# A change to a kernel

A Trainium2 kernel in Tile. Each change is traced through the code before it is run; then its result is given, and at the end why.

## The inputs

From the reference program:

~~~python
D_MODEL = 1024
BATCH = 1
SEQ = 256
DEPTH = 2
DEC_BATCH = 1
DEC_SEQ = 1024
PAST_LEN = 256
GRID_W = 64
HEAD_DIM = 64
CHUNK = 128
A_WIDTH = D_MODEL // 2
A_GROUPS = 4
A_GROUP_CH = A_WIDTH // A_GROUPS
B_HEADS = (D_MODEL // 2) // HEAD_DIM
B_KV_HEADS = B_HEADS // 4
C_HEADS = D_MODEL // HEAD_DIM
NA_MAX_ROWS = 8
NA_COLS = 16
D_FF = ((8 * D_MODEL // 3 + 255) // 256) * 256
ROPE_BASE = 10000.0
EPS = 1e-6
Q_BLOCK = 128
N_EVEN = (DEPTH + 1) // 2
N_ODD = DEPTH // 2
EVEN_SPLITS = (A_WIDTH, 2 * A_WIDTH, 2 * A_WIDTH + B_HEADS * HEAD_DIM, 2 * A_WIDTH + (B_HEADS + B_KV_HEADS) * HEAD_DIM)
EVEN_IN = 2 * A_WIDTH + (B_HEADS + 2 * B_KV_HEADS) * HEAD_DIM
ODD_IN = 3 * C_HEADS * HEAD_DIM
NEG = -1e30
kernel_name = 'hybrid_gmlp_gqa_natten_prefix_dit_step'
_drawn_inputs = setup_inputs
def setup_inputs(seed: int = 0) -> dict:
    key = jax.random.key(seed)
    ks = iter(jax.random.split(key, 32))
    def nrm(shape, scale):
        return jax.random.normal(next(ks), shape, jnp.float32) * scale
    def gain(shape):
        return 1.0 + nrm(shape, 0.01)
    d = D_MODEL
    return {
        'x_prompt': nrm((BATCH, SEQ, d), 1.0),
        'x_sample': nrm((DEC_BATCH, DEC_SEQ, d), 1.0),
        'cache_attn_k': nrm((DEC_BATCH, N_EVEN, PAST_LEN, B_KV_HEADS, HEAD_DIM), 1.0),
        'cache_attn_v': nrm((DEC_BATCH, N_EVEN, PAST_LEN, B_KV_HEADS, HEAD_DIM), 1.0),
        'cache_na_k': nrm((DEC_BATCH, N_ODD, PAST_LEN, C_HEADS, HEAD_DIM), 1.0),
        'cache_na_v': nrm((DEC_BATCH, N_ODD, PAST_LEN, C_HEADS, HEAD_DIM), 1.0),
        'c': nrm((DEC_BATCH, d), 1.0),
        'c_ctx': nrm((d,), 1.0),
        'mod_w': nrm((DEPTH, d, 6 * d), 0.5 * d ** -0.5),
        'mod_b': nrm((DEPTH, 6 * d), 0.01),
        'norm_mix_pre': gain((DEPTH, d)),
        'norm_mix_post': gain((DEPTH, d)),
        'norm_ffn_pre': gain((DEPTH, d)),
        'norm_ffn_post': gain((DEPTH, d)),
        'even_w_in': nrm((N_EVEN, d, EVEN_IN), d ** -0.5),
        'even_w_out': nrm((N_EVEN, d, d), d ** -0.5),
        'sgu_w': nrm((N_EVEN, A_GROUPS, CHUNK, CHUNK), CHUNK ** -0.5),
        'sgu_b': gain((N_EVEN, A_GROUPS, CHUNK)),
        'sgu_norm': gain((N_EVEN, A_WIDTH)),
        'q_norm': gain((N_EVEN, HEAD_DIM)),
        'k_norm': gain((N_EVEN, HEAD_DIM)),
        'odd_w_in': nrm((N_ODD, d, ODD_IN), d ** -0.5),
        'odd_w_out': nrm((N_ODD, d, d), d ** -0.5),
        'na_rpb': nrm((N_ODD, C_HEADS, 2 * NA_MAX_ROWS - 1, 2 * NA_COLS - 1), 0.02),
        'ffn_w_in': nrm((DEPTH, d, 2 * D_FF), d ** -0.5),
        'ffn_w_out': nrm((DEPTH, D_FF, d), D_FF ** -0.5),
    }
def setup_inputs(seed=0):
    import zlib
    import numpy as np
    out = dict(_drawn_inputs(seed))
    spreads = {}
    factors = {'cache_attn_k': 8.0,
     'cache_attn_v': 8.0,
     'norm_mix_pre': 5.597,
     'norm_mix_post': 8.0,
     'norm_ffn_pre': 8.0,
     'norm_ffn_post': 8.0,
     'sgu_b': 8.0,
     'sgu_norm': 8.0,
     'q_norm': 8.0,
     'k_norm': 5.868,
     'na_rpb': 196.133,
     'cache_na_k': 8.0,
     'cache_na_v': 8.0}
    for name, (base, spread) in spreads.items():
        noise = np.random.default_rng([zlib.crc32(name.encode()), seed]).standard_normal(out[name].shape)
        drawn = base * np.exp(spread * noise) if base else spread * noise
        out[name] = __import__('jax').numpy.asarray(drawn.astype(out[name].dtype))
    for name, factor in factors.items():
        out[name] = (out[name] * factor).astype(out[name].dtype)
    return out
~~~

## The kernel

This version passes the check below. Parts that the changes do not touch are left out, as marked.

~~~python
# ... lines 1 to 3 stand in the diff
import concourse.tile as tile
from concourse import mybir
from concourse._compat import with_exitstack
from concourse.masks import make_identity
F32 = mybir.dt.float32
F32R = mybir.dt.float32r
BF16 = mybir.dt.bfloat16
AF = mybir.ActivationFunctionType
ALU = mybir.AluOpType
AX = mybir.AxisListType
P = 128
D = 1024
KT = D // P
NP_TOK = 256
NL = 1024
TOK = NP_TOK + NL
# ... lines 20 to 25 left out
U_KV, U_Q, U_V, U_U, U_O0, U_F0 = 0, 2, 6, 10, 14, 22
U_I1 = U_F0 + 3 * MT
U_O1 = U_I1 + 24
U_F1 = U_O1 + 8
# ... lines 30 to 33 left out
def trunk_kernel(ctx: ExitStack, tc: tile.TileContext, A: dict, O: dict):
    nc = tc.nc
    PE, ACT, DVE, POOL, SP = nc.tensor, nc.scalar, nc.vector, nc.gpsimd, nc.sync
    sb = ctx.enter_context(tc.tile_pool(name="sb", bufs=1))
    ps = ctx.enter_context(tc.tile_pool(name="ps", bufs=1, space=bass.MemoryType.PSUM))
    dr = ctx.enter_context(tc.tile_pool(name="dr", bufs=1, space=bass.MemoryType.DRAM))
# ... lines 40 to 43 left out
    def tile_of(tag, bufs, slot):
        def make(shape, dt=F32):
# ... lines 46 to 51 left out
    s5 = tile_of("s5", 17, 5120)
    t2 = tile_of("t2", 5, 2048)
    def sm(n):
        return sb.tile([P, n], F32, tag=f"sm{n}", bufs=12 if n == 1 else 4, name=name("sm"))
    def bank(shape=(P, 512)):
        return ps.tile(list(shape), F32, tag="B", bufs=3, name=name("B"))
    def bank_c(shape=(P, 512)):
        return ps.tile(list(shape), F32, tag="C", bufs=1, name=name("C"))
    def bank2(shape=(P, 1024)):
        return ps.tile(list(shape), F32, tag="A", bufs=2, name=name("A"))
    def const(shape, dt=F32, n="c"):
        return sb.tile(list(shape), dt, name=name(n))
    ident = const([P, P])
# ... lines 65 to 69 left out
    hh = const([P, KT, TOK], F32R, "hh")
    hl = const([P, KT, TOK], F32R, "hl")
# ... lines 72 to 76 left out
    ACT.activation(cond, cond, AF.Silu, bias=zerob)
    gate_d = dr.tile([2, 2, 2, D], F32, name="gate_d")
    o_d = [dr.tile([KT, P, TOK], F32, name=f"o_d{l}") for l in range(2)]
    x_d = [dr.tile([TOK, D], F32, name=f"x_d{i}") for i in range(3)]
    def rows(t):
        return slice(t * P, (t + 1) * P)
# ... lines 83 to 88 left out
    def split(hi, lo, src, eng=None, hi_eng=None):
# ... lines 90 to 93 left out
        (eng or DVE).tensor_tensor(lo, src, f32(hi), op=ALU.subtract)
    def wload(i, make=None):
        r = raw([P, 1024])
        SP.dma_start(r, A["wall"][i])
        make = make or wt
# ... lines 99 to 101 left out
    def mm3_steps(out, terms, per=1000):
        n = len(terms)
        for i, (sh, sl, mh, ml) in enumerate(terms):
            PE.matmul(out, sh, mh, start=i == 0, stop=False)
            PE.matmul(out, sh, ml, start=False, stop=False)
            PE.matmul(out, sl, mh, start=False, stop=i == n - 1)
            if (i + 1) % per == 0 and i < n - 1:
                yield
    def mm3(out, terms):
        for _ in mm3_steps(out, terms):
            pass
    def rstd_of(ss, n, scale, eps=EPS):
        v, r = sm(n), sm(n)
# ... lines 115 to 139 stand in the diff
        for sv in range(2):
            part = 2 * g + sv
            if part in (2, 5):
                for jk in range(2):
                    j = 2 * sv + jk
                    SP.dma_start(
# ... lines 146 to 151 stand in the diff
        tv = tr.rearrange("p b (j r) -> p b j r", j=4)
        for sv in range(2):
            part = 2 * g + sv
            if part in (2, 5):
                continue
            w, what = part // 3, part % 3
            for r in range(2):
                src = tv[:, :, 2 * sv : 2 * sv + 2, r].rearrange("p b j -> p j b")
                dst = mods[:, l, w, r, 1 - what, :].rearrange("p (j b) -> p j b", b=4)
# ... lines 161 to 165 left out
    def sumsq(src, n=D):
        junk, ss = t2([P, n], BF16), sm(1)
        ACT.activation(junk, src, AF.Square, bias=zerob, accum_out=ss)
# ... lines 169 to 174 left out
    def prenorm_cols(t, xh, l, w, wide):
        if wide:
            tr = bank2((P, KT, P))
            trs = [tr[:, k, :] for k in range(KT)]
        else:
            trs = []
            for _ in range(2):
                tr = bank((P, 4, P))
# ... lines 183 to 194 left out
        POOL.tensor_tensor(g, g, gp, op=ALU.mult)
# ... lines 196 to 203 left out
        DVE.scalar_tensor_tensor(nx, y, rs, gate, op0=ALU.mult, op1=ALU.mult)
        DVE.tensor_tensor(nx, nx, xt, op=ALU.add)
# ... lines 206 to 209 left out
    def put_q(hi, lo, src, scale):
        if scale == 1.0:
            ACT.copy(hi, src)
            DVE.tensor_tensor(lo, src, f32(hi), op=ALU.subtract)
        else:
            ACT.activation(hi, src, AF.Copy, bias=0.0, scale=scale)
            DVE.scalar_tensor_tensor(lo, src, scale, f32(hi), op0=ALU.mult, op1=ALU.subtract)
    def halves(base):
        return slice(base, base + 64), slice(64 - base, 128 - base)
    def put_k(kh, kl, src, base):
        a, o = halves(base)
        ACT.copy(kh[a], src)
        h = f32(kh[a])
# ... lines 223 to 251 stand in the diff
            if used + n > 512:
                groups.append(cur)
                cur, used = [], 0
            cur.append((e, used))
            used += n
        groups.append(cur)
        ntot, done = len(entries), [0]
        def spread(grp):
            tr = bank()
            for (kt, nk, qs), at in grp:
                for i, (a, col) in enumerate(qs):
                    c0 = at + i * P
                    PE.transpose(tr[0:nk, c0 : c0 + P], ptiles[a][:, col : col + nk], ident)
            th, tl = t2([P, 512], F32R), t2([P, 512], F32R)
            runs = []
            for (kt, nk, qs), at in grp:
                w = P * len(qs)
                if runs and runs[-1][0] == nk:
                    runs[-1][2] = at + w
                else:
                    runs.append([nk, at, at + w])
            for nk, c0, c1 in runs:
# ... lines 274 to 279 stand in the diff
                v = vof(kt)[0:nk]
                first = done[0] == 0
# ... lines 282 to 321 stand in the diff
    SP.dma_start(gains, A["gqk"].to_broadcast([P, 10, 64]))
    DVE.tensor_scalar(gains[:, 2:], gains[:, 2:], 0.125, None, op0=ALU.mult)
    def head_norm(src, h0, nh, t, dst):
        n = nh * 64
        sq, qn = t2([P, n]), t2([P, n])
        ss = sm(nh)
        ACT.activation(sq, src, AF.Square, bias=zerob)
        DVE.tensor_reduce(ss, sq.rearrange("p (h d) -> p h d", d=64), axis=AX.X, op=ALU.add)
        rs = rstd_of(ss, nh, 1.0 / 64)
        q3 = qn.rearrange("p (h d) -> p h d", d=64)
        d3 = dst.rearrange("p (h d) -> p h d", d=64)
        DVE.tensor_tensor(q3, src.rearrange("p (h d) -> p h d", d=64), rs[:, :, None].to_broadcast([P, nh, 64]), op=ALU.mult)
        if t < 2:
            DVE.tensor_tensor(d3, q3, gains[:, h0 : h0 + nh, :], op=ALU.mult)
            return
        DVE.tensor_tensor(q3, q3, gains[:, h0 : h0 + nh, :], op=ALU.mult)
        POOL.tensor_tensor(d3, q3, rope[:, 0, t - 2, None, :].to_broadcast([P, nh, 64]), op=ALU.mult)
        qv = qn.rearrange("p (h a b c) -> p h a b c", a=2, b=2, c=16)
        ov = sq.rearrange("p (h a b c) -> p h a b c", a=2, b=2, c=16)
        sv = rope[:, 1, t - 2, :].rearrange("p (a b c) -> p a b c", a=2, b=2)
        for b in range(2):
            DVE.tensor_tensor(ov[:, :, :, b, :], qv[:, :, :, 1 - b, :], sv[:, None, :, b, :].to_broadcast([P, nh, 2, 16]), op=ALU.mult)
        DVE.tensor_tensor(dst, dst, sq, op=ALU.add)
    def in_proj_rows(acc, t, units, nk, n):
        terms = []
        for k in range(KT):
            h, l = units[k // nk]
            c = slice((k % nk) * n, (k % nk + 1) * n)
            terms.append((hh[:, k, rows(t)], hl[:, k, rows(t)], h[:, c], l[:, c]))
        mm3(acc, terms)
    kh0 = [s5([P, 1280], F32R) for _ in range(2)]
    kl0 = [s5([P, 1280], F32R) for _ in range(2)]
    v0 = [s5([P, 10, P], F32R) for _ in range(2)]
    kvp = s5([P, 2, 2, 256], F32R)
    vp = t2([P, 2, 2, P], F32R)
    kv_units = [wload(U_KV + i) for i in range(2)]
    st = {}
    def front_load(t):
        st["x", t] = x_load(A["x"][rows(t), :])
    def front_rows(t):
        st["xh", t] = prenorm_rows(st.pop(("x", t)))
    def front_cols(t):
        prenorm_cols(t, st.pop(("xh", t)), 0, 0, True)
    def front_kv(t):
        acc = bank((P, 256))
        st["acc", t] = acc
        in_proj_rows(acc, t, kv_units, 4, 256)
    def front_norm(t):
        acc = st.pop(("acc", t))
        kr = t2([P, P])
        head_norm(acc[:, 0:P], 0, 2, t, kr)
        vt = acc[:, P:].rearrange("p (g d) -> p g d", g=2)
        if t < 2:
            SP.dma_start(O["attn_k"][rows(t), :], kr)
            v32 = t2([P, P])
            DVE.tensor_copy(v32, acc[:, P:])
            SP.dma_start(O["attn_v"][rows(t), :], v32)
        for g in range(2):
            vd = vp[:, g, t, :] if t < 2 else v0[g][:, t - 2, :]
            split(vd[:, 0:64], vd[:, 64:128], vt[:, g, :])
        st["kr", t] = kr
    def front_keys(t):
        tr = bank_c((P, P))
        PE.transpose(tr, st.pop(("kr", t)), ident)
        for g in range(2):
            src = tr[64 * g : 64 * g + 64, :]
            if t < 2:
                put_k(kvp[:, g, 0, rows(t)], kvp[:, g, 1, rows(t)], src, 64 * g)
            else:
                put_k(kh0[g][:, rows(t - 2)], kl0[g][:, rows(t - 2)], src, 64 * g)
    pipeline(ORDER, (0, front_load), (1, front_rows), (3, front_kv), (2, front_cols), (4, front_keys), (3, front_norm))
    for g in range(2):
        ck = t2([P, 256])
        SP.dma_start(ck, A["ck0"][g])
        split(kh0[g][:, 1024:], kl0[g][:, 1024:], ck)
        cv = t2([P, 2, 64])
# ... lines 398 to 482 stand in the diff
        DVE.tensor_tensor(tmp, tmp, src, op=ALU.mult)
        ACT.activation(tmp, tmp, AF.Tanh, bias=zerob, scale=0.7978845608028654)
        DVE.scalar_tensor_tensor(dst, tmp, 1.0, src, op0=ALU.add, op1=ALU.mult)
    v_units = [wload(U_V + i) for i in range(4)]
    sgun = s5([P, 2, 512])
    SP.dma_start(sgun[:, 0], A["sgu_norm"].to_broadcast([P, 512]))
    SP.dma_start(sgun[:, 1], A["sgu_b"].to_broadcast([P, 512]))
    DVE.tensor_scalar(sgun[:, 1], sgun[:, 1], 0.5, None, op0=ALU.mult)
    swr = t2([P, 512])
    SP.dma_start(swr, A["sgu_wT"])
    sw = s5([P, 2, 512], F32R)
    ACT.activation(sw[:, 0], swr, AF.Copy, bias=0.0, scale=0.5)
# ... lines 495 to 500 stand in the diff
    def gate_norm(t):
        acc = st.pop(("acc", t))
        tmp, gv = t2([P, 512]), t2([P, 512])
        gelu(acc, gv, tmp)
        stats, mv = sm(6), sm(2)
        DVE.bn_stats(stats, gv)
        DVE.bn_aggr(mv, stats)
        rs = rstd_of(mv[:, 1:2], 1, 1.0, 4.0 * EPS)
        DVE.tensor_scalar(gv, gv, mv[:, 0:1], rs, op0=ALU.subtract, op1=ALU.mult)
        POOL.tensor_tensor(gv, gv, sgun[:, 0], op=ALU.mult)
        v = s5([P, 2, 512], F32R)
        split(v[:, 0], v[:, 1], gv, POOL)
        vn[t] = v
# ... lines 514 to 519 stand in the diff
        uh, ul = u_units[g]
        acc = bank((P, n))
        st["acc", item] = acc
        mm3(acc, [(uh[:, rows(k)], ul[:, rows(k)], hh[:, k, c0 : c0 + n], hl[:, k, c0 : c0 + n]) for k in range(KT)])
    def gate_mix(item):
        g, (c0, n) = item
        gc = slice(g * P, (g + 1) * P)
        acc = st.pop(("acc", item))
        mix = bank((P, n))
        for i in range(n // P):
            v = vn[c0 // P + i]
            mm3(mix[:, rows(i)], [(v[:, 0, gc], v[:, 1, gc], sw[:, 0, gc], sw[:, 1, gc])])
        tmp, gu = t2([P, n]), t2([P, n])
        gelu(acc, gu, tmp)
        DVE.tensor_tensor(
            tmp.rearrange("p (t q) -> p t q", q=P), mix.rearrange("p (t q) -> p t q", q=P),
            sgun[:, 1, gc][:, None, :].to_broadcast([P, n // P, P]), op=ALU.add,
        )
# ... lines 538 to 543 stand in the diff
        gate = {}
        def load(t):
            if t in (0, 2):
                gate[t] = gate_load(l, 0, 0 if t < 2 else 1)
            of = raw([P, KT, P])
            SP.dma_start(of, o_d[l][:, :, rows(t)].rearrange("k p t -> p k t"))
            oh, ol = s5([P, KT, P], F32R), s5([P, KT, P], F32R)
            split(oh, ol, of, POOL)
            st["o", t] = oh, ol
        def product(t):
# ... lines 554 to 557 left out
            for half, w in ((0, w0), (1, w1)):
                terms = []
# ... lines 560 to 567 left out
        def cols(t):
            prenorm_cols(t, st.pop(("xh", t)), l, 1, False)
        pipeline(ORDER, (0, load), (1, product), (2, cols), (1, norms))
    def ffn(l, ubase, xsrc, dsts, extra, tail):
        y = {t: s5([P, D]) for t in ORDER}
        units, gate = {}, {}
        def product(item):
# ... lines 575 to 581 stand in the diff
            st["acc", item] = acc
            mm3(acc[:, 0, 0:n], [(gh[:, rows(k)], gl[:, rows(k)], hh[:, k, cols], hl[:, k, cols]) for k in range(KT)])
            mm3(acc[:, 1, 0:n], [(uh[:, rows(k)], ul[:, rows(k)], hh[:, k, cols], hl[:, k, cols]) for k in range(KT)])
        def gating(item):
            m, (c0, n) = item
            acc = st.pop(("acc", item))
            s = t2([P, n])
# ... lines 589 to 593 left out
        def add(m, gu, i, t):
            oh, ol = units[m][2]
            for half in range(2):
                part = bank()
                hc = slice(half * 512, half * 512 + 512)
                mm3(part, [(gu[:, 0, rows(i)], gu[:, 1, rows(i)], oh[:, hc], ol[:, hc])])
                if m == 0:
                    DVE.tensor_copy(y[t][:, hc], part)
                else:
                    DVE.tensor_tensor(y[t][:, hc], y[t][:, hc], part, op=ALU.add)
        waiting = []
        def norms(t):
# ... lines 606 to 608 left out
            if l == 0:
                waiting.append((t, prenorm_rows(nx)))
        def cols():
            if waiting:
                t, xh = waiting.pop(0)
                prenorm_cols(t, xh, 1, 0, True)
        def output(item):
            m, (c0, n) = item
            gu = st.pop(("gu", item))
            for i in range(n // P):
                t = c0 // P + i
                add(m, gu, i, t)
                if m == MT - 1:
                    if len(waiting) > 1:
                        cols()
                    norms(t)
        pipeline([(m, c) for m in range(MT) for c in CH], (0, product), (1, output), (0, gating))
        while waiting:
# ... lines 627 to 635 stand in the diff
            staged["kvq"[i]] = s5([P, TOK])
        order = [(i, c) for c in CH for i in range(3)] if pair == 0 else [(i, c) for i in range(3) for c in CH]
        for i, (c0, n) in order:
            h, l = units[i]
            cols = slice(c0, c0 + n)
            acc = bank_c((P, n))
            yield from mm3_steps(acc, [(h[:, rows(k)], l[:, rows(k)], hh[:, k, cols], hl[:, k, cols]) for k in range(KT)], 2)
            ACT.copy(staged["kvq"[i]][:, cols], acc)
            yield
    staged = {}
    gen = in_proj_cols(0, staged)
# ... lines 647 to 653 stand in the diff
    finish(gen)
    for pair in range(8):
        kst, vst, qst = staged["k"], staged["v"], staged["q"]
        fc = slice(pair * P, (pair + 1) * P)
        kh1 = [s5([P, 1280], F32R) for _ in range(2)]
        kl1 = [s5([P, 1280], F32R) for _ in range(2)]
        v1 = [s5([P, 10, P], F32R) for _ in range(2)]
        q1 = [wt([P, NL], F32R) for _ in range(2)]
# ... lines 662 to 671 left out
        for i in range(2):
            tr = bank((P, 4, P))
# ... lines 674 to 678 left out
        tr = bank((P, 4, P))
# ... lines 680 to 684 left out
        for i in range(2):
            SP.dma_start(O["na_k"][rows(i), fc], kvrow[:, i, :])
            SP.dma_start(O["na_v"][rows(i), fc], kvrow[:, 2 + i, :])
        ost = s5([P, TOK])
        for j in range(2):
            b = 64 * j
            a, o = halves(b)
            pk = s5([P, 4, 256], F32R)
            put_k(pk[:, 0], pk[:, 1], kst[a, 0:256], b)
# ... lines 694 to 704 stand in the diff
        fill = filler(gen)
        for j in range(2):
            h, b = 2 * pair + j, 64 * j
            bt = s5([P, 14, 64])
            SP.dma_start(bt[0:64], A["rpbT"][h, :, 1:15, :])
            SP.dma_start(bt[64:128], A["rpbT"][h, :, 0:14, :])
            POOL.tensor_tensor(bt, bt, nmask[:, None, :].to_broadcast([P, 14, 64]), op=ALU.add)
            bi = s5([P, 9, 64])
# ... lines 713 to 717 left out
            for qq in range(4):
                ent = {}
                for a in range(2):
                    tq = 2 * qq + a
                    r0, nr = ((0 if tq < 2 else 8), 8) if tq in WIN else (2 * tq - 4, 9)
                    for r in range(0, nr, 2):
# ... lines 724 to 769 stand in the diff
def _units_m(w):
    return w.reshape(KT, P, -1, P).transpose(2, 1, 0, 3).reshape(-1, P, 1024)
def _rope_tables():
    nf = 16
    t = np.arange(NL)
    freqs = (10000.0 ** (-np.arange(nf, dtype=np.float32) / nf)).astype(np.float32)
    ang = [(pos.astype(np.float32)[:, None] * freqs[None, :]).astype(np.float32) for pos in (t // 64, t % 64)]
    cos, sin = [np.cos(a).astype(np.float32) for a in ang], [np.sin(a).astype(np.float32) for a in ang]
    c = np.concatenate([cos[0], cos[0], cos[1], cos[1]], axis=1)
    s = np.concatenate([-sin[0], sin[0], -sin[1], sin[1]], axis=1)
    return np.stack([c, s]).reshape(2, 8, P, 64).transpose(2, 0, 1, 3)
def layout(i):
    i = {k: np.asarray(v) for k, v in i.items()}
    z = {}
    z["x"] = np.concatenate([i["x_prompt"][0], i["x_sample"][0]])
    z["cT"] = np.stack([i["c_ctx"], i["c"][0]]).reshape(2, KT, P).transpose(2, 1, 0)
    z["mod_w"] = i["mod_w"]
    z["mod_b"] = np.repeat(i["mod_b"].reshape(2, 3, 4, 512), 32, axis=2)
    pre = np.stack([i["norm_mix_pre"], i["norm_ffn_pre"]], axis=1)
# ... lines 789 to 795 stand in the diff
        g, up = _units_m(i["ffn_w_in"][l][:, 0:FF]), _units_m(i["ffn_w_in"][l][:, FF:])
        o = i["ffn_w_out"][l].reshape(MT, P, D)
        return [np.stack([g, up, o], axis=1).reshape(-1, P, 1024)]
    u += out_units(i["even_w_out"][0]) + ffn_units(0)
    w = i["odd_w_in"][0]
    q, k, v = (_units_m(w[:, a * D : (a + 1) * D]) for a in range(3))
    u += [np.stack([k, v, q], axis=1).reshape(-1, P, 1024)]
    u += out_units(i["odd_w_out"][0]) + ffn_units(1)
    z["wall"] = np.concatenate(u)
    z["sgu_wT"] = i["sgu_w"][0].transpose(2, 0, 1).reshape(P, 512)
    z["sgu_b"] = i["sgu_b"][0].reshape(1, 512)
    z["sgu_norm"] = i["sgu_norm"].reshape(1, 512)
    z["gqk"] = np.concatenate([i["k_norm"]] * 2 + [i["q_norm"]] * 8)[None]
    def cache_k(c):
        kt = c[0, 0].transpose(1, 2, 0)
        return np.concatenate([kt, kt], axis=1)
    def cache_v(c):
        return c[0, 0].transpose(1, 0, 2).reshape(-1, 2, P, 64).transpose(0, 2, 1, 3)
    z["ck0"], z["cv0"] = cache_k(i["cache_attn_k"]), cache_v(i["cache_attn_v"])
    z["ck1"], z["cv1"] = cache_k(i["cache_na_k"]), cache_v(i["cache_na_v"])
    cols = np.arange(64)
    idx = np.clip(cols[None, :] - cols[:, None] + 15, 0, 30)
# ... lines 818 to 845 left out
~~~

## The check

Each version is built for the chip and then run in the instruction-level simulator with its race detector on. The run must end, and the outputs must be finite and agree with the reference within bounds. A version can fail by a data race, a semaphore race, a deadlock, NaN or inf, wrong values, a read of memory that it has not written, or a refusal by the build. The simulator fills memory that was never written with NaN and refuses most reads of bytes that still belong to an earlier tile. Tile gives a tile its slot at its first write; tiles of one tag take their slots in the order in which the code first writes them, while other ready work may be reordered; a deadlock over slots is found when the kernel is built.

## Change 1, to the kernel above

~~~diff
--- before.py
+++ after.py
@@ -1,3 +1,4 @@
+import itertools
 from contextlib import ExitStack
 import numpy as np
 import concourse.bass as bass
@@ -115,25 +116,36 @@
         DVE.tensor_scalar(v, ss, scale, eps, op0=ALU.mult, op1=ALU.add)
         POOL.tensor_tensor(r, v, mhalf[:, 0:n], op=ALU.pow)
         return r
-    def mod_group(l, g):
+    def finish(gen):
+        for _ in gen:
+            pass
+    def filler(gen):
+        def fill(n):
+            for _ in range(n):
+                next(gen, None)
+        return fill
+    def mod_steps(l, g):
         cT = t2([P, KT, 32])
         DVE.memset(cT, 0.0)
         DVE.tensor_copy(cT[:, :, 0:2], cond)
-        acc = bank_c()
-        for k in range(KT):
+        def load(k):
+            got = []
             for half in range(2):
                 r = raw([P, 1024])
                 c0 = g * 2048 + half * 1024
-                SP.dma_start(r, A["mod_w"][l, k * P : (k + 1) * P, c0 : c0 + 1024])
-                for jj in range(2):
-                    j = half * 2 + jj
-                    PE.matmul(
-                        acc[32 * j : 32 * j + 32, :],
-                        cT[:, k, :],
-                        r[:, jj * 512 : jj * 512 + 512],
-                        start=k == 0,
-                        stop=k == KT - 1,
-                    )
+                SP.dma_start(r, A["mod_w"][l, rows(k), c0 : c0 + 1024])
+                got.append(r)
+            return got
+        nxt = load(0)
+        yield
+        acc = bank_c()
+        for k in range(KT):
+            for j in range(4):
+                jj = slice((j % 2) * 512, (j % 2) * 512 + 512)
+                PE.matmul(acc[32 * j : 32 * j + 32, :], cT[:, k, :], nxt[j // 2][:, jj], start=k == 0, stop=k == KT - 1)
+            if k < KT - 1:
+                nxt = load(k + 1)
+            yield
         bias, res = t2([P, 512]), t2([P, 512])
         SP.dma_start(bias, A["mod_b"][l, g])
         DVE.tensor_tensor(res, acc, bias, op=ALU.add)
@@ -146,6 +158,7 @@
                         gate_d[l, part // 3, :, jk * 512 : jk * 512 + 512],
                         res[32 * j : 32 * j + 2, :],
                     )
+        yield
         tr = bank_c((P, 4, P))
         for b in range(4):
             PE.transpose(tr[:, b, :], res[:, b * P : (b + 1) * P], ident)
@@ -223,29 +236,34 @@
         DVE.tensor_tensor(kl[a], src, h, op=ALU.subtract)
         ACT.copy(kh[o], src)
         DVE.tensor_tensor(kl[o], src, h, op=ALU.subtract)
-    def softmax_rows(parts, width, nm, scaler, make=None):
-        p = (make or s5)([P, width])
-        sums = []
-        for src, at, n in parts:
-            z = sm(1)
-            ACT.activation(p[:, at : at + n], src, AF.Exp, bias=nm, accum_out=z)
-            sums.append(z)
-        z = sums[0]
-        if len(sums) > 1:
-            z = sm(1)
-            DVE.tensor_tensor(z, sums[0], sums[1], op=ALU.add)
-        rz = sm(1)
-        DVE.reciprocal(rz, z)
-        if scaler is POOL:
-            POOL.tensor_tensor(p, p, rz.to_broadcast([P, width]), op=ALU.mult)
-        else:
-            DVE.tensor_scalar(p, p, rz, None, op0=ALU.mult)
-        return p
+    class Softmax:
+        def __init__(self, width, scaler):
+            self.width, self.scaler = width, scaler
+        def exp(self, parts, nm):
+            self.p = s5([P, self.width])
+            self.sums = []
+            for src, at, n in parts:
+                z = sm(1)
+                ACT.activation(self.p[:, at : at + n], src, AF.Exp, bias=nm, accum_out=z)
+                self.sums.append(z)
+        def scale(self):
+            p, z = self.p, self.sums[0]
+            if len(self.sums) > 1:
+                z = sm(1)
+                DVE.tensor_tensor(z, self.sums[0], self.sums[1], op=ALU.add)
+            rz = sm(1)
+            DVE.reciprocal(rz, z)
+            if self.scaler is POOL:
+                POOL.tensor_tensor(p, p, rz.to_broadcast([P, self.width]), op=ALU.mult)
+            elif self.scaler is ACT:
+                ACT.activation(p, p, AF.Copy, bias=0.0, scale=rz)
+            else:
+                DVE.tensor_scalar(p, p, rz, None, op0=ALU.mult)
     def negmax(src):
         m = sm(1)
         DVE.tensor_reduce(m, src, axis=AX.X, op=ALU.max, negate=True)
         return m
-    def pv(ptiles, entries, vof, out, fill):
+    def pv_steps(ptiles, entries, vof, out_of):
         groups, cur, used = [], [], 0
         for e in entries:
             n = P * len(e[2])
@@ -274,6 +292,7 @@
                 split(th[0:nk, c0:c1], tl[0:nk, c0:c1], tr[0:nk, c0:c1])
             return grp, th, tl
         def add(grp, th, tl):
+            out = out_of()
             for (kt, nk, qs), at in grp:
                 w = P * len(qs)
                 o0 = qs[0][0] * P
@@ -282,40 +301,73 @@
                 done[0] += 1
                 PE.matmul(out[:, o0 : o0 + w], v, th[0:nk, at : at + w], start=first, stop=False)
                 PE.matmul(out[:, o0 : o0 + w], v, tl[0:nk, at : at + w], start=False, stop=done[0] == ntot)
-        last = None
+        wait = []
         for grp in groups:
-            cur = spread(grp)
-            fill(1)
-            if last:
-                add(*last)
-            last = cur
-        fill(1)
-        add(*last)
+            if len(wait) > 1:
+                add(*wait.pop(0))
+            wait.append(spread(grp))
+            yield
+        while wait:
+            add(*wait.pop(0))
+            yield
     def put_o(o, dst, base):
         a, other = halves(base)
         ACT.copy(dst, o[other, :])
         DVE.tensor_tensor(dst, o[a, :], dst, op=ALU.add)
-    def no_fill(n):
-        pass
     class Stream:
         def __init__(self):
             self.last = None
-        def job(self, first, second):
-            got = first()
-            self.flush()
-            self.last = lambda: second(got)
-        def flush(self):
+        def job(self, job, fill=lambda: None):
+            steps = self.last.values() if self.last else iter(())
+            if job:
+                job.scores(0)
+            next(steps, None)
+            next(steps, None)
+            if job:
+                job.exps(0)
+                job.scores(1)
+            fill()
+            for i, _ in enumerate(steps):
+                if job and i == 1:
+                    job.exps(1)
+                fill()
             if self.last:
-                self.last()
-            self.last = None
+                self.last.store()
+            if job:
+                job.scale()
+            self.last = job
+    class Job:
+        def __init__(self, width, scores_of, entries, vof, store, scalers):
+            self.soft = [Softmax(width, e) for e in scalers]
+            self.scores_of, self.entries, self.vof, self.store_to = scores_of, entries, vof, store
+            self.got, self.x, self.done = {}, None, 0
+        def scores(self, a):
+            self.got[a] = self.scores_of(a)
+        def exps(self, a):
+            self.soft[a].exp(*self.got[a])
+            self.done = a + 1
+        def scale(self):
+            if self.done < 2:
+                self.exps(1)
+            for x in self.soft:
+                x.scale()
+        def bank(self):
+            if self.x is None:
+                self.x = bank((P, 2, 256))
+            return self.x
+        def values(self):
+            return pv_steps([x.p for x in self.soft], self.entries, self.vof, lambda: self.bank()[:, 0, :])
+        def store(self):
+            self.store_to(self.x[:, 0, :])
     def prompt_scores(q_of, kh, kl):
-        s = bank((P, 2, 256))
-        for a in range(2):
-            PE.matmul(s[:, a, :], q_of(a), kh, start=True, stop=False)
-            PE.matmul(s[:, a, :], q_of(a), kl, start=False, stop=True)
-        return [softmax_rows([(s[:, a, :], 0, 256)], 256, negmax(s[:, a, :]), DVE) for a in range(2)]
+        s = bank2((P, 2, 512))
+        def scores(a):
+            PE.matmul(s[:, a, 0:256], q_of(a), kh, start=True, stop=False)
+            PE.matmul(s[:, a, 0:256], q_of(a), kl, start=False, stop=True)
+            return [(s[:, a, 0:256], 0, 256)], negmax(s[:, a, 0:256])
+        return scores
     FULL2 = [(kt, P, [(0, kt * P), (1, kt * P)]) for kt in range(2)]
-    mod_group(0, 0)
+    finish(mod_steps(0, 0))
     rope = s5([P, 2, 8, 64])
     SP.dma_start(rope, A["rope"])
     gains = s5([P, 10, 64])
@@ -398,85 +450,79 @@
         SP.dma_start(cv, A["cv0"][g])
         split(v0[g][:, 8:10, 0:64], v0[g][:, 8:10, 64:128], cv)
     q_units = [wload(U_Q + i) for i in range(4)]
-    def query_steps(tiles, q):
-        for i, t in enumerate(tiles):
-            acc = bank_c()
-            in_proj_rows(acc, t, q_units, 2, 512)
-            yield
-            qr = t2([P, 512])
-            head_norm(acc, 2, 8, t, qr)
-            yield
-            tr = bank_c((P, 4, P))
-            for j in range(4):
-                PE.transpose(tr[:, j, :], qr[:, j * P : (j + 1) * P], ident)
-            for b in range(2):
-                a, o = halves(64 * b)
-                for g in range(2):
-                    src = tr[a, 2 * g : 2 * g + 2, :]
+    def query_steps(tiles, q, room, per=1000):
+        for g in range(2):
+            for i, t in enumerate(tiles):
+                acc = room()
+                terms = []
+                for k in range(KT):
+                    h, l = q_units[2 * g + k // 4]
+                    c = slice((k % 4) * 256, (k % 4 + 1) * 256)
+                    terms.append((hh[:, k, rows(t)], hl[:, k, rows(t)], h[:, c], l[:, c]))
+                yield from mm3_steps(acc, terms, per)
+                qr = t2([P, 256])
+                head_norm(acc, 2 + 4 * g, 4, t, qr)
+                yield "next"
+                tr = room().rearrange("p (j c) -> p j c", j=2)
+                for j in range(2):
+                    PE.transpose(tr[:, j, :], qr[:, j * P : (j + 1) * P], ident)
+                for b in range(2):
+                    a, o = halves(64 * b)
                     dst = q[g].rearrange("p (j b) c -> p j b c", b=2)[:, :, b, rows(i)]
-                    put_q(dst[a], dst[o], src, 1.0)
-            yield
-    def finish(gen):
-        for _ in gen:
-            pass
-    def filler(gen):
-        def fill(n):
-            for _ in range(n):
-                next(gen, None)
-        return fill
+                    put_q(dst[a], dst[o], tr[a], 1.0)
+                yield "next"
     def new_q():
         return [s5([P, 4, 256], F32R) for _ in range(2)]
     stream = Stream()
     qpairs = [(2, 3), (4, 5), (6, 7), (8, 9), (0, 1)]
     qcur = new_q()
-    finish(query_steps(qpairs[0], qcur))
+    finish(query_steps(qpairs[0], qcur, lambda: bank((P, 256))))
+    KEYS = [(kt, P, [(0, kt * P), (1, kt * P)]) for kt in range(10)]
     for iq, tiles in enumerate(qpairs):
         qnext, gen = None, iter(())
         if iq < 4:
             qnext = new_q()
-            gen = query_steps(qpairs[iq + 1], qnext)
+            gen = query_steps(qpairs[iq + 1], qnext, lambda: stream.last.bank()[:, 1, :], 3)
         ost = raw([P, 4, 256])
         for h in range(8):
-            def first(h=h, tiles=tiles, qcur=qcur):
-                g = h // 4
-                if tiles[0] == 0:
-                    return prompt_scores(lambda a: qcur[g][:, h % 4, rows(a)], kvp[:, g, 0], kvp[:, g, 1])
-                pts = []
-                sc = bank_c((P, 2, 256))
-                ss = []
-                for a in range(2):
-                    qs = qcur[g][:, h % 4, rows(a)]
-                    s = bank2()
-                    for c in range(2):
-                        cc = slice(c * 512, c * 512 + 512)
-                        PE.matmul(s[:, cc], qs, kh0[g][:, cc], start=True, stop=False)
-                        PE.matmul(s[:, cc], qs, kl0[g][:, cc], start=False, stop=True)
-                    PE.matmul(sc[:, a, :], qs, kh0[g][:, 1024:], start=True, stop=False)
-                    PE.matmul(sc[:, a, :], qs, kl0[g][:, 1024:], start=False, stop=True)
-                    ss.append(s)
-                for a in range(2):
-                    m1, m2, m = negmax(ss[a]), negmax(sc[:, a, :]), sm(1)
-                    DVE.tensor_tensor(m, m1, m2, op=ALU.min)
-                    pts.append(softmax_rows([(ss[a], 0, 1024), (sc[:, a, :], 1024, 256)], 1280, m, POOL))
-                return pts
-            def second(pts, h=h, tiles=tiles, ost=ost):
-                g, base = h // 4, 64 * (h % 2)
-                o = bank((P, 256))
-                if tiles[0] == 0:
-                    pv(pts, FULL2, lambda kt: vp[:, g, kt, :], o, no_fill)
-                else:
-                    ent = [(kt, P, [(0, kt * P), (1, kt * P)]) for kt in range(10)]
-                    pv(pts, ent, lambda kt: v0[g][:, kt, :], o, no_fill)
+            g, base = h // 4, 64 * (h % 2)
+            def scores(a, h=h, g=g, qcur=qcur, sc=[]):
+                if a == 0:
+                    sc[:] = [bank_c((P, 2, 256))]
+                qs = qcur[g][:, h % 4, rows(a)]
+                s = bank2()
+                for c in range(2):
+                    cc = slice(c * 512, c * 512 + 512)
+                    PE.matmul(s[:, cc], qs, kh0[g][:, cc], start=True, stop=False)
+                    PE.matmul(s[:, cc], qs, kl0[g][:, cc], start=False, stop=True)
+                x = sc[0][:, a, :]
+                PE.matmul(x, qs, kh0[g][:, 1024:], start=True, stop=False)
+                PE.matmul(x, qs, kl0[g][:, 1024:], start=False, stop=True)
+                m1, m2, m = negmax(s), negmax(x), sm(1)
+                DVE.tensor_tensor(m, m1, m2, op=ALU.min)
+                return [(s, 0, 1024), (x, 1024, 256)], m
+            def store(o, h=h, base=base, ost=ost, tiles=tiles):
                 put_o(o, ost[base : base + 64, h // 2, :], base)
                 if h == 7:
                     SP.dma_start(o_d[0][4:8, :, tiles[0] * P : tiles[0] * P + 256].rearrange("k p t -> p k t"), ost)
-            stream.job(first, second)
-            next(gen, None)
+            if tiles[0] == 0:
+                job = Job(
+                    256, prompt_scores(lambda a, h=h, g=g, qcur=qcur: qcur[g][:, h % 4, rows(a)], kvp[:, g, 0], kvp[:, g, 1]),
+                    FULL2, lambda kt, g=g: vp[:, g, kt, :], store, (DVE, DVE),
+                )
+            else:
+                job = Job(1280, scores, KEYS, lambda kt, g=g: v0[g][:, kt, :], store, (POOL, ACT))
+            state = {"go": stream.last is not None}
+            def fill(state=state, gen=gen):
+                if state["go"]:
+                    state["go"] = next(gen, "next") != "next"
+            stream.job(job, fill)
+            while state["go"]:
+                fill()
         finish(gen)
         qcur = qnext
-    stream.flush()
-    mod_group(0, 1)
-    mod_group(0, 2)
+    stream.job(None)
+    mod_fill = filler(itertools.chain(mod_steps(0, 1), mod_steps(0, 2)))
     def gelu(src, dst, tmp):
         ACT.activation(tmp, src, AF.Square, bias=zerob)
         DVE.tensor_scalar(tmp, tmp, 0.044715, 1.0, op0=ALU.mult, op1=ALU.add)
@@ -495,6 +541,7 @@
     DVE.scalar_tensor_tensor(sw[:, 1], swr, 0.5, f32(sw[:, 0]), op0=ALU.mult, op1=ALU.subtract)
     vn = {}
     def gate_v(t):
+        mod_fill(1)
         acc = bank()
         st["acc", t] = acc
         in_proj_rows(acc, t, v_units, 2, 512)
@@ -514,6 +561,7 @@
     pipeline(ORDER, (0, gate_v), (0, gate_norm))
     u_units = {}
     def gate_u(item):
+        mod_fill(1)
         g, (c0, n) = item
         if g not in u_units:
             u_units[g] = wload(U_U + g)
@@ -538,6 +586,7 @@
         POOL.tensor_tensor(gu, gu, tmp, op=ALU.mult)
         SP.dma_start(o_d[0][g, :, c0 : c0 + n], gu)
     pipeline([(g, c) for g in range(4) for c in CH], (0, gate_u), (1, gate_mix))
+    mod_fill(100)
     def out_proj(l, ubase, xsrc, dst):
         w0 = [wload(ubase + i) for i in range(4)]
         w1 = [wload(ubase + 4 + i, s5) for i in range(4)]
@@ -575,7 +624,7 @@
             m, (c0, n) = item
             if m not in units:
                 units[m] = [wload(ubase + 3 * m + i) for i in range(3)]
-                extra(m)
+            extra(1)
             (gh, gl), (uh, ul), _ = units[m]
             cols = slice(c0, c0 + n)
             acc = bank2((P, 2, 512))
@@ -627,9 +676,6 @@
             tail()
             cols()
     out_proj(0, U_O0, A["x"], x_d[0])
-    def extra0(m):
-        if m in (2, 8, 14):
-            mod_group(1, (m - 2) // 6)
     def in_proj_cols(pair, staged):
         units = [wload(U_I1 + 3 * pair + i) for i in range(3)]
         for i in range(3):
@@ -647,7 +693,7 @@
     def tail0():
         for _ in range(4):
             next(gen, None)
-    ffn(0, U_F0, x_d[0], lambda t: x_d[1][rows(t), :], extra0, tail0)
+    ffn(0, U_F0, x_d[0], lambda t: x_d[1][rows(t), :], filler(itertools.chain(*(mod_steps(1, g) for g in range(3)))), tail0)
     nmask = const([P, 64])
     SP.dma_start(nmask, A["nmask"])
     WIN = {0: 7, 1: 5, 6: 3, 7: 1}
@@ -694,11 +740,11 @@
             put_q(pk[a, 2], pk[o, 2], qst[a, 0:256], 0.125)
             pvv = pk[:, 3].rearrange("p (t d) -> p t d", d=P)
             split(pvv[:, :, 0:64], pvv[:, :, 64:128], kvrow[:, 2:4, b : b + 64])
-            def second(pts, pvv=pvv, b=b, ost=ost):
-                o = bank((P, 256))
-                pv(pts, FULL2, lambda kt: pvv[:, kt, :], o, no_fill)
-                put_o(o, ost[b : b + 64, 0:256], b)
-            stream.job(lambda pk=pk: prompt_scores(lambda a: pk[:, 2, rows(a)], pk[:, 0], pk[:, 1]), second)
+            stream.job(Job(
+                256, prompt_scores(lambda a, pk=pk: pk[:, 2, rows(a)], pk[:, 0], pk[:, 1]),
+                FULL2, lambda kt, pvv=pvv: pvv[:, kt, :],
+                lambda o, b=b, ost=ost: put_o(o, ost[b : b + 64, 0:256], b), (DVE, DVE),
+            ))
         staged, gen = {}, iter(())
         if pair < 7:
             gen = in_proj_cols(pair + 1, staged)
@@ -724,46 +770,40 @@
                         ent.setdefault(((r0 + r) // 2, min(P, 64 * (nr - r))), []).append((a, 256 + 64 * r))
                 entries = [(8 + i, P, [(0, i * P), (1, i * P)]) for i in range(2)]
                 entries += [(kt, nk, qs) for (kt, nk), qs in sorted(ent.items(), key=lambda e: (-len(e[1]), -e[0][1], e[0][0]))]
-                def first(qq=qq, j=j, bt=bt, bi=bi, q1=q1, kh1=kh1, kl1=kl1):
-                    pts = []
-                    for a in range(2):
-                        tq = 2 * qq + a
-                        qs = q1[j][:, rows(tq)]
-                        if tq in WIN:
-                            r0, nr = (0 if tq < 2 else 8), 8
-                            bias = bt[:, WIN[tq] - 1 : WIN[tq] + 7, :]
-                        else:
-                            r0, nr = 2 * tq - 4, 9
-                            bias = bi
-                        nw = 64 * nr
-                        s = bank2()
-                        for o0, n, k0 in ((0, 256, 1024), (256, 256, 64 * r0), (512, nw - 256, 64 * r0 + 256)):
-                            PE.matmul(s[:, o0 : o0 + n], qs, kh1[j][:, k0 : k0 + n], start=True, stop=False)
-                            PE.matmul(s[:, o0 : o0 + n], qs, kl1[j][:, k0 : k0 + n], start=False, stop=True)
-                        mc, m, nm = sm(1), sm(1), sm(1)
-                        DVE.tensor_reduce(mc, s[:, 0:256], axis=AX.X, op=ALU.max)
-                        win = s[:, 256 : 256 + nw].rearrange("p (r c) -> p r c", c=64)
-                        DVE.tensor_tensor_reduce(win, win, bias, 1.0, mc, ALU.add, ALU.max, m)
-                        DVE.tensor_scalar(nm, m, -1.0, None, op0=ALU.mult)
-                        pts.append(softmax_rows([(s[:, 0 : 256 + nw], 0, 256 + nw)], 256 + nw, nm, DVE))
-                    fill(1)
-                    return pts
-                def second(pts, qq=qq, j=j, b=b, v1=v1, ost=ost, entries=entries, pair=pair, fill=fill):
-                    o = bank((P, 256))
-                    pv(pts, entries, lambda kt: v1[j][:, kt, :], o, fill)
+                def scores(a, qq=qq, j=j, bt=bt, bi=bi, q1=q1, kh1=kh1, kl1=kl1):
+                    tq = 2 * qq + a
+                    qs = q1[j][:, rows(tq)]
+                    if tq in WIN:
+                        r0, nr = (0 if tq < 2 else 8), 8
+                        bias = bt[:, WIN[tq] - 1 : WIN[tq] + 7, :]
+                    else:
+                        r0, nr = 2 * tq - 4, 9
+                        bias = bi
+                    nw = 64 * nr
+                    s = bank2()
+                    for o0, n, k0 in ((0, 256, 1024), (256, 256, 64 * r0), (512, nw - 256, 64 * r0 + 256)):
+                        PE.matmul(s[:, o0 : o0 + n], qs, kh1[j][:, k0 : k0 + n], start=True, stop=False)
+                        PE.matmul(s[:, o0 : o0 + n], qs, kl1[j][:, k0 : k0 + n], start=False, stop=True)
+                    mc, m, nm = sm(1), sm(1), sm(1)
+                    DVE.tensor_reduce(mc, s[:, 0:256], axis=AX.X, op=ALU.max)
+                    win = s[:, 256 : 256 + nw].rearrange("p (r c) -> p r c", c=64)
+                    DVE.tensor_tensor_reduce(win, win, bias, 1.0, mc, ALU.add, ALU.max, m)
+                    DVE.tensor_scalar(nm, m, -1.0, None, op0=ALU.mult)
+                    return [(s[:, 0 : 256 + nw], 0, 256 + nw)], nm
+                def store(o, qq=qq, j=j, b=b, ost=ost, pair=pair):
                     qc = slice(256 + qq * 256, 512 + qq * 256)
                     put_o(o, ost[b : b + 64, qc], b)
                     if j == 1:
                         SP.dma_start(o_d[1][pair, :, qc], ost[:, qc])
                         if qq == 3:
                             SP.dma_start(o_d[1][pair, :, 0:256], ost[:, 0:256])
-                stream.job(first, second)
+                stream.job(Job(832, scores, entries, lambda kt, j=j, v1=v1: v1[j][:, kt, :], store, (DVE, DVE)), lambda: fill(1))
         finish(gen)
-    stream.flush()
+    stream.job(None)
     out_proj(1, U_O1, x_d[1], x_d[2])
     def last(t):
         return O["yp"][rows(t), :] if t < 2 else O["ys"][rows(t - 2), :]
-    ffn(1, U_F1, x_d[2], last, lambda m: None, lambda: None)
+    ffn(1, U_F1, x_d[2], last, lambda n: None, lambda: None)
 def _units_k(w, n):
     nk = 1024 // n
     return w.reshape(-1, nk, P, n).transpose(0, 2, 1, 3).reshape(-1, P, 1024)
@@ -789,7 +829,7 @@
     z["gpre"] = pre.reshape(2, 2, KT, P).transpose(3, 0, 1, 2)
     z["gpost"] = np.stack([i["norm_mix_post"], i["norm_ffn_post"]], axis=1)
     w = i["even_w_in"][0]
-    u = [_units_k(w[:, 1536:1792], 256), _units_k(w[:, 1024:1536], 512), _units_k(w[:, 512:1024], 512), _units_m(w[:, 0:512])]
+    u = [_units_k(w[:, 1536:1792], 256), _units_k(w[:, 1024:1280], 256), _units_k(w[:, 1280:1536], 256), _units_k(w[:, 512:1024], 512), _units_m(w[:, 0:512])]
     def out_units(w):
         return [_units_k(w[:, 0:512], 512), _units_k(w[:, 512:1024], 512)]
     def ffn_units(l):
~~~

### Trace

1. Hunks in order.
 - `mod_group` becomes generator `mod_steps`: tag C bank held over yields, `cT` in t2, raw tiles prefetched one k ahead.
 - `softmax_rows` becomes class `Softmax` (p in s5, an ACT scaler added).
 - `pv` becomes `pv_steps`, with up to two spread groups waiting.
 - `Stream`/`Job`: `Job.bank()` gives one tag B bank `(P, 2, 256)`. Half 0 takes the value product, half 1 is lent out.
 - `prompt_scores` moves to tag A.
 - `query_steps` is split by g, with 256 columns, `room()` and per=3.
 - The attention loop is rebuilt on jobs.
 - `mod_fill` runs in the gate phases, and `extra(1)` in ffn.
 - The odd layer uses `Job`.
 - `layout` reorders the query weights.

2. Query weights: is the unit order right? `_units_k(w[:,1024:1280],256)` has nk=4, so 1024/4/128 = 2 units per g and 4 in all. `q_units[2 * g + k // 4]` with columns `(k % 4) * 256` matches, so U_V stays at 6. Two heads per transpose, j=0..1 with b=0..1, cover index 2j+b, and `gains` start at 2+4g. This closes.

3. `mod_steps`: do the four column groups disturb each other's bits? Each j writes partitions 32j..32j+31 only. The Trainium skill's PSUM page makes the zero region bank × quadrant, so the starts at k=0 stay apart. Each group yields 1+8+1 = 10 times. `mod_fill(100)` ends layer 0 before `out_proj`. This closes.

4. Tag s5, 17 slots, in the query loop. `kh0`, `kl0`, `v0` take 6, then `kvp` 1, `rope` 1, `gains` 1, `qcur` 2, `qnext` 2, for 13. The previous job's two p tiles and the new job's two make 17. The fit is exact: the next p tile waits on value-product transposes that do not depend on it. This closes.

5. Tags A and C: job n+1 writes `sc` in `scores(0)`, after job n's `exps(1)` was issued either at i == 1 or in `scale`. No earlier reader is left after it in the code. This closes.

6. The shared bank. At iq=0, h=0, `stream.last` is None and `go` is False. At h=1 the last job is head 0, with KEYS: 10 entries of 256 columns, two per group, 5 groups. The order is:
 - `scores(0)`; two `next(steps)`: spread 0 and spread 1, no add yet.
 - `exps(0)`, `scores(1)`, `fill()`: `room()` returns `x[:, 1, :]`; terms k=0..2 are issued, the first with start=True, then the yield at i=2.
 - i=0: `add(0)` with start=True into `x[:, 0, :]`, spread 2; fill: terms 3..5.
 - i=1: `add(1)`, spread 3; `exps(1)`; fill: terms 6, 7, then `head_norm(acc, ...)`, "next".
 - i=2: `add(2)`, spread 4, and so on.

7. Does the start of `add(0)` harm the query sum? Both outputs cover 128 partitions of one 2 KiB bank. By the PSUM page of the Trainium skill a start clears the bits of the whole bank over those quadrants, and the next matmul without it overwrites. On a chip, in this order term 3 would replace the sum of k=0..2, leaving finite but wrong queries. That is a fault at run time; whether the build gets that far depends on the slots.

8. Tag t2, `tile_of("t2", 5, 2048)`: five slots. Long-lived holder: `vp = t2([P, 2, 2, P], F32R)`, read by the prompt jobs of iq=4 through `vp[:, g, kt, :]`, so it holds one slot through the whole query loop. Each spread takes `th, tl`, two slots, freed by that group's add.
 - After spreads 0 and 1: 1+4 = 5.
 - After `add(0)` and spread 2: groups 1 and 2 plus `vp` = 5.
 - After `add(1)` and spread 3: groups 2 and 3 plus `vp` = 5.
 So no sixth slot exists when `head_norm` is reached.

9. `head_norm` asks for `sq, qn = t2(...), t2(...)`, then `qr`. The first write is `ACT.activation(sq, src, AF.Square, ...)` with `src` = `x[:, 1, :]`. Tag order puts sq after th/tl of group 3 and before those of group 4. Can sq get a slot? Only if group 2 or 3 is released, thus after `add(2)` or `add(3)`, since `vp` is released far later.

10. Can `add(2)` run ahead of the Square? It needs no new slot: `x` is already placed and th/tl 2 exist. Other ready work may be reordered, so this would break the cycle if nothing ties the two. However `add(2)` writes `x[:, 0, :]` on PE, and the Square reads `x[:, 1, :]` on ACT: same tile, same bank. Tile serializes any same-bank pair of two engines within a tensor, in code order, so disjoint columns do not free it. The Trainium skill's PSUM page gives the reason: a PE write and an ACT read in one bank × quadrant collide whatever the columns. So `add(2)` waits on the Square.

11. The circle: Square waits for a t2 slot; the slot waits for `add(2)`; `add(2)` waits for the Square. `add(3)` carries the same wait and stands after `add(2)`. Could the earlier Squares show this is harmless? The first query pass, `finish(query_steps(qpairs[0], ...))`, uses its own banks with no waiting spreads, so at most sq, qn, qr and `vp` are live. In the old code no query step ran inside `pv`, and queries used tag C, so the tie did not exist. Even without `vp`, sq would get the fifth slot and `qn`, whose first write on DVE reads the same bank, would wait in the same way.

12. Remaining places. The odd layer's fill steps use tag C and s5 with `ACT.copy`, without t2, and that bank is not shared with the value product. The prompt job has one group, so two t2 tiles. `ACT.activation(p, p, AF.Copy, bias=0.0, scale=rz)` takes a `[P, 1]` scale, which the Trainium skill's ScalarE page allows. Lines 46 to 51, with the body of `make`, are left out; only the tag, count and size passed to it are used here.

13. Weighing: the slot cycle at iq=0, h=1 follows from printed counts and the same-bank ordering, and is found while the build schedules. The cleared accumulation bits of step 7 are a fault too, but only in a run. The forecast is a deadlock over the t2 slots, with step 7's fault next in line if the bank ordering were looser than stated.

Verdict before the run: it deadlocks (chance of passing: 3 in 100).

### Result

The version deadlocked.

~~~text
DeadlockException: Deadlock detected!
Tile t2_299_1433 (needed by I-1436, InstActivation from kernel.py::380) is waiting for a slot of tag 't2' of pool 'sb' (bufs=5); all of that tag's slots are held by t2_290_1395, t2_291_1396, t2_293_1417, t2_294_1418, t2_39_179.
Tile C_346_1602 (needed by I-1608, InstMatmult from kernel.py::499) is waiting for a slot of tag 'C' of pool 'ps' (bufs=1); all of that tag's slots are held by C_311_1481.
Tile B_319_1504 (needed by I-1505, InstMatmult from kernel.py::282) is waiting for a slot of tag 'B' of pool 'ps' (bufs=3); all of that tag's slots are held by B_288_1376, B_304_1452, B_316_1495.
Tile A_360_1639 (needed by I-1640, InstMatmult from kernel.py::496) is waiting for a slot of tag 'A' of pool 'ps' (bufs=2); all of that tag's slots are held by A_325_1518, A_347_1603.
If the tiles on a line above must be live at the same time, raise bufs= for their tag or give some of them another tag.
  line 875, in kernel: with tile.TileContext(nc) as tc:
~~~

## Trying a fix

Steps 8 to 11: `t2_299_1433` at line 380 is `sq`; `t2_39_179` is `vp`, and 290, 291, 293, 294 are two groups' `th, tl`. Query scratch needs room outside t2, and step 7 its own bank. `Job(832, ...)` also scales columns 768 to 831, unwritten for `WIN` tiles.

~~~diff
--- before.py
+++ after.py
@@ -243,4 +243,5 @@
             self.p = s5([P, self.width])
             self.sums = []
+            self.used = sum(n for _, _, n in parts)
             for src, at, n in parts:
                 z = sm(1)
@@ -248,5 +249,5 @@
                 self.sums.append(z)
         def scale(self):
-            p, z = self.p, self.sums[0]
+            p, z = self.p[:, 0 : self.used], self.sums[0]
             if len(self.sums) > 1:
                 z = sm(1)
@@ -255,5 +256,5 @@
             DVE.reciprocal(rz, z)
             if self.scaler is POOL:
-                POOL.tensor_tensor(p, p, rz.to_broadcast([P, self.width]), op=ALU.mult)
+                POOL.tensor_tensor(p, p, rz.to_broadcast([P, self.used]), op=ALU.mult)
             elif self.scaler is ACT:
                 ACT.activation(p, p, AF.Copy, bias=0.0, scale=rz)
@@ -374,7 +375,7 @@
     SP.dma_start(gains, A["gqk"].to_broadcast([P, 10, 64]))
     DVE.tensor_scalar(gains[:, 2:], gains[:, 2:], 0.125, None, op0=ALU.mult)
-    def head_norm(src, h0, nh, t, dst):
+    def head_norm(src, h0, nh, t, dst, work=None):
         n = nh * 64
-        sq, qn = t2([P, n]), t2([P, n])
+        sq, qn = work or (t2([P, n]), t2([P, n]))
         ss = sm(nh)
         ACT.activation(sq, src, AF.Square, bias=zerob)
@@ -461,6 +462,7 @@
                     terms.append((hh[:, k, rows(t)], hl[:, k, rows(t)], h[:, c], l[:, c]))
                 yield from mm3_steps(acc, terms, per)
-                qr = t2([P, 256])
-                head_norm(acc, 2 + 4 * g, 4, t, qr)
+                w = raw([P, 3, 256])
+                qr = w[:, 2]
+                head_norm(acc, 2 + 4 * g, 4, t, qr, (w[:, 0], w[:, 1]))
                 yield "next"
                 tr = room().rearrange("p (j c) -> p j c", j=2)
@@ -483,5 +485,5 @@
         if iq < 4:
             qnext = new_q()
-            gen = query_steps(qpairs[iq + 1], qnext, lambda: stream.last.bank()[:, 1, :], 3)
+            gen = query_steps(qpairs[iq + 1], qnext, lambda: bank((P, 256)), 3)
         ost = raw([P, 4, 256])
         for h in range(8):
~~~

In code order t2 now holds at most `vp` and two groups, five slots. Tag B holds the value bank, one query bank and one spread bank, three slots. The query scratch, 3072 bytes, shares raw with `ost`; that needs two raw slots, and their count is on a left-out line. No tag grows. Scaling only the written columns covers 768-column tiles. The left-out parts, above all in ffn and the odd layer, remain the risk. Chance of passing: 77 in 100.

The patched version passed the check.

The run bears out that the slot circle is gone and that raw has slots enough. Its count is on a left-out line, so the run does not show that two would do. It proves neither the separate query bank nor the `self.used` slice alone, and nothing ran on a chip. The patch cures the fault, but gives up the lent half bank: query banks, value bank and spread transposes now compete for three B slots. `bank((P, 2, 256))` in `Job.bank` could shrink to `(P, 256)`.

## Why change 1 failed

Tile keeps two engines' accesses to one bank of one tile in code order, disjoint columns included. A group frees its `th, tl` only through its `add`, so a bank reader placed before that `add` may not need a slot that the `add` has to free. Before the change, queries used `bank_c()` and ran outside `pv`.

Two rules cover faults that no run showed. A start clears the bits of the whole bank over the quadrants written, so two sums open in one bank on the same quadrants cannot both start. And a tile may be scaled only where it was written: the former `softmax_rows` call took `256 + nw` as its width, which kept the scaling inside the written columns, while the change fixed the width at 832.

On a chip. The build stops while the instructions are being ordered, so no program exists and nothing reaches a chip.

The trace in hindsight. The forecast was right, and steps 8 to 11 decided it.

Two side statements are false. Step 9: "asks for `sq, qn = t2(...), t2(...)`, then `qr`": `query_steps` makes `qr` first and passes it as `dst`; only its first write comes after. Step 11: "at most sq, qn, qr and `vp` are live" counts one query tile, four slots; the next tile's `sq`, on another bank, can take the fifth. Neither bears on the finding.

Step 7's fault is real in the code, though not run: `add(0)` starts between terms 2 and 3. The patched version lacks it, since the query sum has a bank of its own. Step 12 looks at the odd layer's slots but misses that `Job(832, ...)` scales columns that tiles with `nr` = 8 leave unwritten.

To carry over. When work is interleaved into a pipeline and borrows part of a PSUM bank that the pipeline's later matmuls write, count the slots of every tag its bank readers need while the pipeline's groups are still waiting, long-lived tiles included, since those groups cannot be released before the readers run.
